# A change to a kernel

A Trainium2 kernel in raw Bass. Each change is traced through the code before it is run; then its result is given, and at the end why.

## The inputs

From the reference program:

~~~python
D_MODEL = 2048
BATCH = 1
SEQ = 256
DEPTH = 1
BLOCK = 128
N_BRANCH = 4
BRANCH_W = D_MODEL // 4
A_HEADS = 4
A_HD = BRANCH_W // (2 * A_HEADS)
B_WIDTH = BRANCH_W
B_BLOCKS = 8
B_CONV = 4
B_C = 8.0
C_HEADS = 4
C_HD = BRANCH_W // C_HEADS
D_HEADS = 8
D_KV = 2
D_GROUP = D_HEADS // D_KV
D_HD = BRANCH_W // D_HEADS
WINDOW = 128
D_FF = -(-8 * D_MODEL // (3 * 256)) * 256
IN_SIZES = (
    2 * A_HEADS * A_HD, 2 * A_HEADS * A_HD, 2 * A_HEADS * A_HD,
    B_WIDTH, B_WIDTH,
    C_HEADS * C_HD, C_HEADS * C_HD, C_HEADS * C_HD, C_HEADS,
    D_HEADS * D_HD, D_KV * D_HD, D_KV * D_HD,
    N_BRANCH * D_MODEL,
)
IN_COLS = sum(IN_SIZES)
RMS_EPS = 1e-6
NEG_INF = -1e30
BLK = 128
EPS = 1e-6
NEG = -1e30
TINY = 1e-30
FORCE = 1e4
A_DILATIONS = (1, 4, 16)
A_WINDOWS = (128, 512, 2048)
A_GROUPS = 3
A_HD_2 = 128
B_HEADS = 16
B_KV = 2
B_REP = B_HEADS // B_KV
B_HD = 64
CMP_LEN = 32
CMP_STRIDE = 16
CMP_HIDDEN = 128
SLC_LEN = 64
N_SEL = 16
WIN = 512
N_BRANCH_2 = 2
def setup_inputs(seed=0):
    out = dict(first_inputs(seed))
    for name, value in second_inputs(seed + 1).items():
        if name != "x":
            out[name + "_2"] = value
    return out
def setup_inputs(seed=0):
    import zlib
    import numpy as np
    out = dict(_drawn_inputs(seed))
    spreads = {}
    factors = {'b_gate': 5.916,
     'diff_lk1': 2.735,
     'diff_lq2': 2.823,
     'diff_subln': 3.683,
     'lru_ba': 8.0,
     'lru_bx': 8.0,
     'swa_sinks': 8.0,
     'norm_ffn': 2.813,
     'norm_mix_2': 6.435,
     'pe_cmp_k_2': 8.0,
     'norm_x_2': 8.0,
     'norm_mem_2': 8.0,
     'norm_ffn_2': 34.68,
     'norm_final_2': 32.313}
    for name, (base, spread) in spreads.items():
        noise = np.random.default_rng([zlib.crc32(name.encode()), seed]).standard_normal(out[name].shape)
        drawn = base * np.exp(spread * noise) if base else spread * noise
        out[name] = jnp.asarray(drawn.astype(out[name].dtype))
    for name, factor in factors.items():
        out[name] = (out[name] * factor).astype(out[name].dtype)
    return out
~~~

## The kernel

This version passes the check below. Parts that the changes do not touch are left out, as marked.

~~~python
from contextlib import ExitStack, contextmanager
from collections import defaultdict
import math
import numpy as np
import concourse.bass as bass
from concourse import mybir
F32 = mybir.dt.float32
BF16 = mybir.dt.bfloat16
F32R = mybir.dt.float32r
I32 = mybir.dt.int32
U32 = mybir.dt.uint32
ALU = mybir.AluOpType
ACT = mybir.ActivationFunctionType
AX = mybir.AxisListType
P = 128
D = 2048
T = 256
KC = D // P
DFF = 5632
FT = DFF // P
# ... lines 21 to 24 left out
HW = D // 2
# ... lines 26 to 45 left out
def weight_stream():
    full = D
    s = []
    def rows(name, tensor, at, n):
        s.append((name + "_a", 1, [(tensor, at + k, 0, full) for k in range(2)]))
        if n > 4:
            s.append((name, n // 4 - 1, [(tensor, at + 2 + k, 4, full) for k in range(4)]))
        s.append((name + "_z", 1, [(tensor, at + n - 2 + k, 0, full) for k in range(2)]))
# ... lines 54 to 63 left out
    rows("out", "w_out", 0, KC)
    s.append(("ffn", FT // 2, [(w, k, 2, full) for k in range(2) for w in ("w_ffn_gate", "w_ffn_up")]))
    rows("down", "w_ffn_down", 0, FT)
# ... lines 67 to 76 left out
    rows("out2", "w_out_2", 0, KC)
    s.append(("mem_kv", 1, [("w_xkv_2", b + k, 0, full) for k in range(4) for b in (4, 0)]))
    s.append(("cross", 1, [("w_xq_2", k, 0, full) for k in range(4)]))
    rows("xo", "w_xo_2", 0, 4)
    s.append(("pq", 4, [("w_pq_2", k, 4, full) for k in range(4)]))
    for half in range(2):
        e = half * HALF
        s.append((f"u{half}", HALF // 8, [("expert_u_2", e + k, 8, full) for k in range(8)]))
        rows(f"v{half}", "expert_v_2", e, HALF)
    return s
class Counts:
    def __init__(self, engine, sems, found):
        self.engine, self.sems, self.found = engine, sems, found
        self.n = defaultdict(int)
        self.turn, self.per, self.last = None, {}, None
        self.held = {}
    def at(self, key, more=0):
        v = self.n[key] + more
        per = self.per.get(key, 0)
        return v if self.turn is None or not per else self.turn * per + v
    def up(self, key):
        self.n[key] += 1
        self.last = key
# ... lines 100 to 104 left out
    def own(self):
        return self.sems[self.last], self.at(self.last)
    @contextmanager
    def loop(self, name, eng, turns):
        if self.engine == "PE":
            self.last = None
        if self.last is not None:
            eng.wait_ge(*self.own())
        if turns == 1:
            yield 0
            return
        start = dict(self.n)
        self.per, self.held, self.last = LOOP_COUNTS.get(self.engine + " " + name, {}), {}, None
        with eng.Fori(0, turns) as i:
            self.turn = i
            yield i
            if self.last is not None and self.engine != "PE":
                eng.wait_ge(*self.own())
        added = {k: v - start.get(k, 0) for k, v in self.n.items() if v != start.get(k, 0)}
        if added != self.per:
            self.found[self.engine + " " + name] = added
        for k, v in added.items():
            self.n[k] = start.get(k, 0) + turns * v
        self.turn, self.per, self.held = None, {}, {}
# ... lines 129 to 131 left out
LOOP_COUNTS = {
    "PE out": {"begun": 8, "got xkl_ready": 4},
    "PE ffn": {"full_a0": 1, "begun": 8, "full_a1": 1, "full_v4": 1, "full_v5": 1},
    "PE down": {"begun": 8, "got xkl_ready": 4},
    "PE out2": {"begun": 8, "got xkl_ready": 4},
    "PE mem_kv": {"full_h0": 2, "begun": 4, "full_h1": 2, "full_a2": 2},
    "PE pq": {"full_a0": 2, "begun": 8, "full_a1": 2, "full_v2": 2},
    "PE route0": {"full_v2": 2, "full_v3": 2, "full_v4": 2, "full_v5": 2, "got oh_ready": 16, "got lr_ready": 16},
    "PE u0": {"full_a0": 4, "begun": 16, "full_a1": 4},
    "PE v0": {"begun": 8, "got xkl_ready": 4},
    "PE route1": {"full_a2": 2, "full_a3": 2, "full_a4": 2, "full_a5": 2, "got oh_ready": 16, "got lr_ready": 16},
    "PE u1": {"full_a0": 4, "begun": 16, "full_a1": 4},
    "PE v1": {"begun": 8, "got xkl_ready": 4},
    "ACT out": {"hi": 8, "got land0": 1, "got land1": 1, "got land2": 1, "got land3": 1, "xkh_ready": 4},
    "ACT ffn": {"hi": 8, "got land0": 1, "got land1": 1, "got land2": 1, "got land3": 1, "free_a1": 1, "free_a0": 1, "gate_ready": 2},
    "ACT down": {"hi": 8, "got land0": 1, "got land1": 1, "got land2": 1, "got land3": 1, "xkh_ready": 4},
    "ACT out2": {"hi": 8, "got land0": 1, "got land1": 1, "got land2": 1, "got land3": 1, "xkh_ready": 4},
# ... lines 149 to 152 left out
    "ACT v0": {"hi": 8, "got land0": 1, "got land1": 1, "got land2": 1, "got land3": 1, "xkh_ready": 4},
    "ACT route1": {"free_a2": 2, "free_a3": 2, "free_a4": 2, "free_a5": 2},
    "ACT u1": {"hi": 16, "got land0": 2, "got land1": 2, "got land2": 2, "got land3": 2, "free_a1": 4, "free_a0": 4, "gate_ready": 8, "got gate_free": 8},
    "ACT v1": {"hi": 8, "got land0": 1, "got land1": 1, "got land2": 1, "got land3": 1, "xkh_ready": 4},
    "DVE out": {"lo": 8, "got land0": 1, "got land1": 1, "got land2": 1, "got land3": 1, "xkl_ready": 4, "got xkh_ready": 4},
    "DVE ffn": {"lo": 8, "got land0": 1, "got land1": 1, "got land2": 1, "got land3": 1, "got gate_ready": 2, "free_v4": 1, "free_v5": 1},
    "DVE down": {"lo": 8, "got land0": 1, "got land1": 1, "got land2": 1, "got land3": 1, "xkl_ready": 4, "got xkh_ready": 4},
    "DVE out2": {"lo": 8, "got land0": 1, "got land1": 1, "got land2": 1, "got land3": 1, "xkl_ready": 4, "got xkh_ready": 4},
# ... lines 161 to 164 left out
    "DVE v0": {"lo": 8, "got land0": 1, "got land1": 1, "got land2": 1, "got land3": 1, "xkl_ready": 4, "got xkh_ready": 4},
    "DVE route1": {"er_ready": 8, "oh_ready": 16},
    "DVE u1": {"lo": 16, "got land0": 2, "got land1": 2, "got land2": 2, "got land3": 2, "got gate_ready": 8, "gate_free": 8},
    "DVE v1": {"lo": 8, "got land0": 1, "got land1": 1, "got land2": 1, "got land3": 1, "xkl_ready": 4, "got xkh_ready": 4},
# ... lines 169 to 171 left out
def build(nc, dram, out):
# ... lines 173 to 176 left out
    with ctx:
        S = {}
# ... lines 179 to 183 left out
        sem("hi", "lo", "begun")
# ... lines 185 to 199 left out
        ps = ctx.enter_context(nc.psum_tensor("ps", [P, 8, 512], F32))
        hT = sb("hT", [P, KC, T])
        place("x2", 64, 128)
        x2 = sb("x2", [P, KC, 2, T], F32R)
        place("raw", 0, 128)
        xh, xl = x2[:, :, 0, :], x2[:, :, 1, :]
        raw = sb("raw", [P, RING, D])
        wh = sb("wh", [P, 4, HW], F32R)
        wl = sb("wl", [P, 4, HW], F32R)
# ... lines 209 to 213 left out
        ok_cmp = sb("ok_cmp", [P, 2, C_CMP])
        iota = sb("iota", [P, P])
        place("xk", 64, 128)
        xkh = sb("xkh", [P, 2, T], F32R)
        xkl = sb("xkl", [P, 2, T], F32R)
        rstd = sb("rstd", [P, T])
        small = sb("small", [P, 64])
        nmax = sb("nmax", [P, 8])
        ssum = sb("ssum", [P, 8])
        rinv = sb("rinv", [P, 8])
        arena0 = nc.sbuf_base + (64 - nc.sbuf_base) % 128
        arena_bytes = (nc.sbuf_usable_end - arena0) // 64 * 64 - 64
        def at(name, kb, shape, dt=F32):
            size = int(np.prod(shape[1:])) * (2 if dt == BF16 else 4)
            assert kb * 1024 + size <= arena_bytes, (name, kb, size, arena_bytes)
            return nc.alloc_sbuf_tensor_at(name, shape, dt, offset=arena0 + int(kb * 1024))
        y2 = at("y2", 0, [P, 16, 2, T], F32R)
        yh, yl = y2[:, :, 0, :], y2[:, :, 1, :]
        tmp = at("tmp", 32, [P, KC, T])
        xc = at("xc", 32, [P, 4, T])
        gg = at("gg", 36, [P, 4, T])
        rr = at("rr", 40, [P, 4, T])
        ii = at("ii", 44, [P, 4, T])
        wab = at("wab", 48, [P, 2, 4, P])
        aa = at("aa", 52, [P, 4, T])
        tt = at("tt", 56, [P, 4, T])
        xpad = at("xpad", 69, [P, T + 4])
        pr = at("pr", 32, [P, 4, 2, T])
        pt = at("pt", 40, [P, 4, 512])
        qs = at("qs", 48, [P, 3, T])
        ks = at("ks", 51, [P, 3, T])
        vs = at("vs", 54, [P, 6, 2, P])
        nd2 = at("nd2", 60, [P, 3, 2, T])
        triu = at("triu", 66, [P, 2, T])
        gln = at("gln", 68, [P, P])
        mscr = at("mscr", 71, [P, P])
        ysb = at("ysb", 69, [P, 2, P])
        vt = at("vt", 80, [P, T])
        cumq = at("cumq", 70.25, [P, 32])
        small_w = at("small_w", 9, [P, KC * 48])
        dist_i = at("dist_i", 66, [P, 2, T], I32)
        dist_m = at("dist_m", 68, [P, 2, T], I32)
        mask_f = at("mask_f", 76, [P, 2, T])
        w1 = [at("w1k", 24, [P, 16, P]), at("w1v", 16, [P, 16, P])]
        small_h = at("small_h", 76, [P, KC * 48], F32R)
        small_l = at("small_l", 12, [P, KC * 48], F32R)
        narrow = at("narrow", 70, [P, T])
        xw = at("xw", 72, [P, 2, 16, 2, C_CMP])
        kcx = at("kcx", 50, [P, 2, 2, T])
        kd = at("kd", 60, [P, 2, 2, T])
        kcd = at("kcd", 64, [P, 2, 16])
        vcd = at("vcd", 64.125, [P, 2, 64])
        w2 = at("w2", 8, [P, 2, P])
        hid_c = at("hid_c", 64.625, [P, 2, 2 * C_CMP])
        sc = at("sc", 65, [P, 2, 2, 16])
# ... lines 269 to 274 stand in the diff
        f_h = at("f_h", 81, [P, 4 * KC], F32R)
        f_l = at("f_l", 81.25, [P, 4 * KC], F32R)
        mix2 = at("mix2", 66, [P, KC, T])
        gt_b = at("gt_b", 24, [P, 8, T])
        gt_c = at("gt_c", 50, [P, 4, T])
        mtmp = at("mtmp", 56, [P, T])
        hidT = at("hidT", 0, [P, FT, T])
        gt2 = at("gt2", 48, [P, 2, T])
        memT = at("memT", 0, [P, KC, T])
        kx = at("kx", 56, [P, 4, T])
        vx = at("vx", 60, [P, 4, 2, P])
        yx = at("yx", 64, [P, 4, T])
        ag = at("ag", 0, [P, HALF, T])
        e1t = rstd
        e2t = at("e2t", 64, [P, T])
        gate_parts = at("gate_parts", 65, [P, 3, T], BF16)
        rest = at("rest", 66.5, [P, T])
        oh_l = at("oh_l", 68, [P, 2, 8, P], BF16)
        oh_r = at("oh_r", 72, [P, 2, 8, HALF], BF16)
        oh_g = at("oh_g", 74, [P, 2, 3, 8, HALF], BF16)
        gt3 = at("gt3", 79, [P, 2, T])
        keysT = at("keysT", 82, [P, 2, P])
        qt = at("qt", 80, [P, 2, T])
        svs = at("svs", 48, [P, 8, 4 * P])
        sv = at("sv", 78, [P, 4, P])
        sv2 = at("sv2", 64, [P, 4, P])
        vtop = at("vtop", 66, [P, 4, TOPK])
        itop = at("itop", 66.25, [P, 4, TOPK], U32)
        itf = at("itf", 66.5, [P, 4, TOPK])
        ctop = at("ctop", 66.75, [P, 2, TOPK])
        cidx = at("cidx", 67, [P, 2, TOPK], U32)
        cij = at("cij", 67.25, [P, 2, 2, TOPK], U32)
        cijf = at("cijf", 67.75, [P, 2, 2, TOPK])
        cand = at("cand", 69, [P, 2, 256])
        cand2 = at("cand2", 71, [P, 2, 256])
        eqb = at("eqb", 73, [P, 2, 256])
        etab = at("etab", 75, [P, 3, 2, P])
        def p_col(name, j=0, n=1):
            o, w = PARAMS[name]
            return par[:, o + j:o + j + n]
        def p_dyn(name, j):
            o, w = PARAMS[name]
            return par[:, bass.ds(j + o, 1)]
        def one(ap3):
            return ap3.rearrange("p o t -> p (o t)")
        def dyn(t, j):
            return t[:, j, :] if isinstance(j, int) else one(t[:, bass.ds(j, 1), :])
        def reg(b):
            return ps[:, b, 0:T]
        Y_AT = {1: 0, 0: 4, 2: 0, 3: 4}
        def gate_b(j):
            return gt_c[:, j - 8, :] if 8 <= j < 12 else gt_b[:, j % 12, :]
        UP_BANKS = ((4, 5), (2, 3))
        route_base = []
        marks = {}
# ... lines 330 to 334 left out
        def _(sp):
# ... lines 336 to 343 left out
            def send(chunk, turn, ordinal, slot):
                tensor, first, step, width = chunk
# ... lines 346 to 348 left out
                src = dram[tensor]
                if isinstance(first, tuple):
                    t0, n, c0, c1 = first
                    src = src[t0:t0 + n, :, c0:c1].rearrange("t p w -> p t w")
                    sp.dma_start(raw[:, slot, :].rearrange("p (t w) -> p t w", t=n), src).then_inc(S[f"land{slot}"], 16)
                    return
                idx = first + (step * turn if step else 0)
                src = src[idx] if isinstance(idx, int) else src[bass.ds(idx, 1)].rearrange("o p w -> (o p) w")
                sp.dma_start(raw[:, slot, 0:width], src).then_inc(S[f"land{slot}"], 16)
# ... lines 358 to 372 left out
        def _(pe):
            k = Counts("PE", S, found)
            mm = nc.tensor.matmul
            fresh = []
            def reserve(*banks):
                for b in banks:
                    for e in "av":
                        key = f"full_{e}{b}"
                        if k.held.get(key, 0) != k.n[key]:
                            hold(pe, S[f"free_{e}{b}"], k.at(key))
                            k.held[key] = k.n[key]
            def unit():
                pe.wait_ge(S["hi"], k.at("begun", 1))
                pe.wait_ge(S["lo"], k.at("begun", 1))
                return k.n["begun"] % 4
            def high():
                pe.wait_ge(S["hi"], k.at("begun", 1))
                return k.n["begun"] % 4
            def low():
                pe.wait_ge(S["lo"], k.at("begun"))
            def begin(ins, first):
                if first:
                    ins.then_inc(*k.up("begun"))
            def quarter(kc):
                if fresh and kc % 4 == 0:
                    pe.wait_ge(*fresh[kc // 4])
            def tile_T(b, reader="a"):
                reserve(b)
                o = reg(b)
                for kc0 in range(0, KC, 8):
                    j = high()
                    for kc in range(kc0, kc0 + 8):
                        quarter(kc)
                        c = slice(kc % 8 * P, (kc % 8 + 1) * P)
                        begin(mm(o, wh[:, j, c], xh[:, kc, :], start=kc == 0, stop=False), kc % 8 == 0)
                        mm(o, wh[:, j, c], xl[:, kc, :], start=False, stop=False)
                    low()
                    for kc in range(kc0, kc0 + 8):
                        c = slice(kc % 8 * P, (kc % 8 + 1) * P)
                        m = mm(o, wl[:, j, c], xh[:, kc, :], start=False, stop=kc == KC - 1)
                m.then_inc(*k.up(f"full_{reader}{b}"))
                fresh.clear()
            def turn_V(taken, b):
                reserve(taken, b)
                for i in range(2):
                    m = nc.tensor.transpose(ps[:, b, i * P:(i + 1) * P], vt[:, i * P:(i + 1) * P], ident[:])
                m.then_inc(*k.up(f"full_a{b}"))
            def parts_T(parts):
                kc = 0
                for b, y0, nk in parts:
                    reserve(b)
                    o = reg(b)
                    for n in range(nk):
                        if kc % 8 == 0:
                            j = unit()
                        c = slice(kc % 8 * P, (kc % 8 + 1) * P)
                        begin(mm(o, wh[:, j, c], yh[:, y0 + n, :], start=n == 0, stop=False), kc % 8 == 0)
                        mm(o, wh[:, j, c], yl[:, y0 + n, :], start=False, stop=False)
                        m = mm(o, wl[:, j, c], yh[:, y0 + n, :], start=False, stop=n == nk - 1)
                        kc += 1
                    m.then_inc(*k.up(f"full_v{b}"))
            def fill_gate(j):
                tile_T(0 if j % 2 else 1)
            def fill_mix(n, q):
                if q == 0:
# ... lines 438 to 445 stand in the diff
                    for t in range(t0, t0 + 8):
                        o = ps[:, t // 2, (t % 2) * T:(t % 2 + 1) * T]
# ... lines 448 to 454 stand in the diff
                        c = slice(t % 8 * P, (t % 8 + 1) * P)
                        m = mm(o, wl[:, j, c], xkh[:, x, :], start=False, stop=last,
                               skip_group_check=True)
                        if last and t % 2 == 1:
                            m.then_inc(*k.up(f"full_v{t // 2}"))
# ... lines 460 to 466 stand in the diff
                            rows(False, False)
                rows(False, False)
                rows(False, True)
            def sum_squares():
                reserve(0)
                for q in range(4):
                    pe.wait_ge(*k.next("sq_ready"))
                    for kc in range(4 * q, 4 * q + 4):
                        m = mm(ps[:, 0, 0:T], ones[:], tmp[:, kc, :], start=kc == 0, stop=kc == KC - 1)
                m.then_inc(*k.up("full_v0"))
            def normed_x():
                fresh.extend([k.next("xl_ready") for q in range(4)])
            def small_mm(b, width, wh_s, wl_s):
                reserve(b)
                pe.wait_ge(*k.next("small_lo"))
                for kc in range(KC):
                    c, o = slice(kc * width, (kc + 1) * width), ps[0:width, b, 0:T]
                    mm(o, wh_s[:, c], xh[:, kc, :], start=kc == 0, stop=False)
                    mm(o, wh_s[:, c], xl[:, kc, :], start=False, stop=False)
                    m = mm(o, wl_s[:, c], xh[:, kc, :], start=False, stop=kc == KC - 1)
                m.then_inc(*k.up(f"full_a{b}"))
            def small_turn(b, width, reader):
                reserve(b)
                for tq in range(2):
                    m = nc.tensor.transpose(ps[:, b, tq * 64:tq * 64 + width], narrow[0:width, tq * P:(tq + 1) * P],
                                            ident[0:width, 0:width])
                m.then_inc(*k.up(f"full_{reader}{b}"))
            def staged(*banks):
                reserve(*banks)
            def qk(b, q, key, lo=0, hi=P, more=None):
                reserve(b)
                for i in range(2):
                    o = ps[:, b, i * T:(i + 1) * T]
                    m = mm(o, q[lo:hi, i * P:(i + 1) * P], key[lo:hi, :], start=True, stop=more is None)
                    if more is not None:
                        m = more(o)
                m.then_inc(*k.up(f"full_v{b}"))
            BLOCKS = ((0, 0), (1, 0), (1, 1), (0, 1))
            def turn_probs(maps, n_blocks=3):
                for m in maps:
                    reserve(2 + m)
                    for n, (i, kt) in enumerate(BLOCKS[:n_blocks]):
                        ins = nc.tensor.transpose(ps[:, 2 + m, n * P:(n + 1) * P],
                                                  pr[:, m, i, kt * P:(kt + 1) * P], ident[:])
                    ins.then_inc(*k.up(f"full_a{2 + m}"))
            def pv_T(o, v, m, first, last):
                mm(o, v(0), pt[:, m, 0:T], start=first, stop=False, skip_group_check=True)
                return mm(o[:, P:T], v(1), pt[:, m, T:T + P], start=False, stop=last, skip_group_check=True)
            pe.wait_ge(S["table_ready"], 1)
            sum_squares()
            normed_x()
            for ct in range(4):
                tile_T(0, "v")
                tile_T(1)
                pe.wait_ge(*k.next("conv_ready"))
                if ct == 0:
                    pe.wait_ge(S["gates_in"], 16)
                for gate in range(2):
                    reserve(2 + gate)
                    mm(ps[:, 2 + gate, 0:T], wab[:, gate, ct, :], xc[:, ct, :], start=True,
                       stop=True).then_inc(*k.up(f"full_a{2 + gate}"))
            for h in range(4):
# ... lines 529 to 542 left out
                reserve(6)
                v = vs[:, h % 2]
                mm(ps[:, 6, 0:P], pt[:, 0, 0:P], v[:, 0, :], start=True, stop=True)
                mm(ps[:, 6, P:T], pt[:, 0, P:T], v[:, 0, :], start=True, stop=False)
                mm(ps[:, 6, P:T], pt[:, 0, T:T + P], v[:, 1, :], start=False,
# ... lines 548 to 550 left out
                reserve(6)
# ... lines 552 to 554 left out
            def less_cum(o):
                for st in range(2):
                    m = mm(o, cumq[:, 16 + st:17 + st].to_broadcast([P, P]), triu[:, st, :],
                           start=False, stop=st == 1)
                return m
            for h in range(4):
# ... lines 561 to 564 left out
                turn_V(0, 4)
                if h == 0:
                    small_turn(7, 4, "v")
                tile_T(0)
                if h == 0:
                    pe.wait_ge(*k.next("lsm_c"))
                    reserve(7)
                    for i in range(2):
                        for st in range(2):
                            m = mm(ps[:, 7, 4 * i:4 * i + 4], triu[:, st, i * P:(i + 1) * P],
                                   cumq[:, 8 + 4 * st:12 + 4 * st], start=st == 0, stop=st == 1)
                    m.then_inc(*k.up("full_v7"))
                fill_gate(4 * h)
                staged(0)
                pe.wait_ge(*k.next("cum_ready"))
                qk(2, qs[:, 0], ks[:, 0], more=less_cum)
                fill_gate(4 * h + 1)
                fill_gate(4 * h + 2)
                pe.wait_ge(*k.next("normed"))
                turn_probs([0])
                fill_gate(4 * h + 3)
                staged(2, 4)
                reserve(6)
                pv_T(ps[:, 6, 0:T], lambda kt: vs[:, h % 2, kt, :], 0, True, True).then_inc(*k.up("full_v6"))
                fill_mix(0, h)
            tile_T(0)
            tile_T(1)
            for pair in range(4):
                tile_T(0)
                if pair == 0:
                    turn_V(1, 4)
                fill_gate(4 * pair)
                staged(0)
                for hh in range(2):
                    qk(2 + hh, qs[:, 0], ks[:, 1 + pair // 2], 64 * hh, 64 * hh + 64)
                fill_gate(4 * pair + 1)
                fill_gate(4 * pair + 2)
                pe.wait_ge(*k.next("normed"))
                turn_probs([0, 1])
                fill_gate(4 * pair + 3)
                staged(2, 3, 4)
                reserve(6)
                g = pair // 2
                for hh in range(2):
                    m = pv_T(ps[64 * hh:64 * hh + 64, 6, 0:T], lambda kt: vs[:, 0, kt, 64 * g:64 * g + 64],
                             hh, True, True)
                m.then_inc(*k.up("full_v6"))
                fill_mix(2, pair)
            for q in range(4):
                for t in range(4):
                    fill_gate(4 * q + t)
                fill_mix(3, q)
            k.n["got y_ready"] = 16
            residual("out", KC)
# ... lines 619 to 629 stand in the diff
            normed_x()
            def dil_finish(hh):
                pe.wait_ge(*k.next("normed"))
                turn_probs([0, 1, 2])
                staged(2, 3, 4)
                reserve(6)
                for g in range(3):
                    m = pv_T(ps[:, 6, 0:T], lambda kt: vs[:, 3 * hh + g, kt, :], g, g == 0, g == 2)
                m.then_inc(*k.up("full_v6"))
            for h in range(4):
                for g in range(3):
                    c = 9 * h + 3 * g
                    tile_T(c % 2)
                    tile_T((c + 1) % 2)
                    turn_V(c % 2, 5)
                    tile_T(c % 2)
                    if h and g == 0:
                        dil_finish((h - 1) % 2)
                    staged(0, 1)
                    qk(2 + g, qs[:, g], ks[:, g])
            tile_T(0)
            tile_T(1)
            tile_T(0)
            dil_finish(1)
            tile_T(1)
            turn_V(0, 5)
            tile_T(0)
            tile_T(1)
            turn_V(0, 5)
            small_mm(7, 48, small_h, small_l)
            def compress(kv):
                pe.wait_ge(*k.next("cmp_in"))
                pe.wait_ge(S["wv_in" if kv else "wk_in"], 32)
                reserve(5)
                for i in range(16):
                    m = mm(ps[:, 5, 0:2 * C_CMP], w1[kv][:, i, :], xw[:, kv, i, :, :].rearrange("p g c -> p (g c)"),
                           start=i == 0, stop=i == 15)
                m.then_inc(*k.up("full_a5"))
            compress(0)
            tile_T(0)
            small_turn(7, 48, "a")
            pe.wait_ge(*k.next("cmp_hid"))
            pe.wait_ge(S["small_in"], 32)
            reserve(7)
            mm(ps[:, 7, 0:2 * C_CMP], w2[:, 0, :], hid_c[:, 0, :], start=True, stop=True).then_inc(*k.up("full_v7"))
            compress(1)
            tile_T(1)
            pe.wait_ge(*k.next("cmp_hid"))
            reserve(7)
            for g in range(2):
                m = mm(ps[0:C_CMP, 7, g * 64:g * 64 + 64], hid_c[:, 1, g * C_CMP:(g + 1) * C_CMP], w2[:, 1, 0:64],
                       start=True, stop=True)
            m.then_inc(*k.up("full_v7"))
            tile_T(0)
            tile_T(1)
            def nsa_turn():
                pe.wait_ge(*k.next("normed"))
                turn_probs([0, 1, 2, 3])
                reserve(7)
# ... lines 689 to 693 left out
            def nsa_values(g):
                reserve(6)
                for hh in range(2):
# ... lines 697 to 699 left out
                    m = mm(o, vcd[0:C_CMP, g, :], ptc[0:C_CMP, hh, :], start=False, stop=True,
                           skip_group_check=True)
                m.then_inc(*k.up("full_v6"))
            for pair in range(8):
# ... lines 704 to 711 left out
                reserve(6, 7)
                for hh in range(2):
                    for i in range(2):
                        m = mm(ps[:, 6 + hh, i * 16:i * 16 + C_CMP], qs[64 * hh:64 * hh + 64, 0, i * P:(i + 1) * P],
# ... lines 716 to 751 left out
            residual("out2", KC)
# ... lines 753 to 760 left out
            def cross_finish(h):
# ... lines 762 to 764 left out
                reserve(6)
                o = ps[:, 6, 0:T]
                mm(o, vx[:, h, 0, :], pt[:, 0, 0:T], start=True, stop=False, skip_group_check=True)
                mm(o[:, P:T], vx[:, h, 1, :], pt[:, 0, T:T + P], start=False, stop=False, skip_group_check=True)
                mm(o[:, 0:P], vx[:, h, 1, :], pt[:, 0, T + P:2 * T], start=False, stop=True,
                   skip_group_check=True).then_inc(*k.up("full_v6"))
# ... lines 771 to 777 left out
            residual("xo", 4)
            def route(b):
                reserve(b)
                for s in range(8):
                    o = ps[:, b, s * HALF:(s + 1) * HALF]
                    for part in range(3):
                        m = mm(o, oh_l[:, b % 2, s, :], oh_g[:, b % 2, part, s, :], start=part == 0, stop=part == 2)
# ... lines 785 to 788 left out
            with k.loop("pq", pe, 4):
                for h in range(2):
# ... lines 791 to 793 left out
                    reserve(2)
                    for i in range(2):
                        for side in range(2):
                            c = (2 * i + side) * P
                            m = mm(ps[:, 2, c:c + P], qt[:, side, i * P:(i + 1) * P], keysT[:, side, :],
                                   start=True, stop=True)
                    m.then_inc(*k.up("full_v2"))
            with k.loop("u0", pe, 8):
# ... lines 802 to 804 left out
            for n in range(3):
                reserve(3 + n)
# ... lines 807 to 810 left out
            with k.loop("route0", pe, 4):
# ... lines 812 to 816 left out
            residual("v0", HALF)
            route_base.append([k.at(f"full_a{2 + b}") for b in range(4)])
            with k.loop("route1", pe, 4):
# ... lines 820 to 824 left out
            with k.loop("u1", pe, 8):
                for b in range(8):
                    tile_T(b % 2)
            residual("v1", HALF)
            sum_squares()
        @block.scalar
        def _(act):
# ... lines 832 to 840 left out
            def half(free=False, width=HW):
# ... lines 842 to 845 left out
                if not free and u >= 4:
                    hold(act, S["begun"], k.at("hi", -2))
                c = u % 2 * HW
                f(wh[:, u % 4, 0:width], raw[:, ring, c:c + width], ACT.Copy).then_inc(*k.up("hi"))
# ... lines 850 to 874 left out
            def xsplit(src, n, begun):
                x = k.n["xkh_ready"] % 2
                hold(act, S["begun"], begun)
                f(xkh[:, x, :], dyn(src, n), ACT.Copy).then_inc(*k.up("xkh_ready"))
            def residual(src, name, n, more=True):
                act.wait_ge(*k.next("src_ready"))
                for j in range(2):
                    xsplit(src, j, k.at("hi", -4))
                if n > 4:
                    with k.loop(name, act, n // 4 - 1) as i:
                        for j in range(4):
                            split()
                            xsplit(src, i * 4 + (2 + j), k.at("hi", -3))
                for j in range(2):
                    split()
                    xsplit(src, n - 2 + j, k.at("hi", -3))
                if more:
                    split()
            def norm(src, arrived=None, parts=True):
                for q in range(4):
# ... lines 895 to 899 left out
                    f(tmp[:, c, :], src[:, c, :], ACT.Square).then_inc(*k.up("sq_ready"))
                act.wait_ge(*k.next("rs_var"))
                f(rstd[:], rstd[:], ACT.Sqrt).then_inc(*k.up("rs_std"))
                if parts:
                    for q in range(4):
                        c = slice(4 * q, 4 * q + 4)
                        act.wait_ge(*k.next("tmp_ready"))
                        f(xh[:, c, :], tmp[:, c, :], ACT.Copy).then_inc(*k.up("xh_ready"))
            def evac(b, dst, scale=None):
                take(b)
                src = ps[:, b, 0:T]
                if scale is None:
                    f(dst, src, ACT.Copy).then_inc(*k.up(f"free_a{b}"))
                else:
                    f(dst, src, ACT.Copy, scale=scale).then_inc(*k.up(f"free_a{b}"))
            def flat(t):
                return t.rearrange("p a b -> p (a b)")
            def exps(maps, joint=False):
                for m in maps:
                    for i in range(2):
# ... lines 920 to 922 left out
                        last = m == maps[-1] and i == 1
                        ins.then_inc(*k.up("exped" if last else "act"))
# ... lines 925 to 1005 left out
            for g in range(2):
                for h in range(2):
                    last = f(ks[64 * h:64 * h + 64, 1 + g, :], ps[64 * g:64 * g + 64, 0, 0:T], ACT.Copy)
                    last.then_inc(*k.up("free_a0" if g + h == 2 else "act"))
# ... lines 1010 to 1035 left out
            with k.loop("ffn", act, FT // 2) as i:
                for n in range(2):
# ... lines 1038 to 1040 left out
                    done_v(4 + n, i + (marks["ffn"][n] + 1))
            residual(hidT, "down", FT)
# ... lines 1043 to 1059 left out
            def spread(b, dst):
                for g in range(2):
                    for h in range(2):
                        last = f(dst[64 * h:64 * h + 64, g, :], ps[64 * g:64 * g + 64, b, 0:T], ACT.Copy)
                        last.then_inc(*k.up(f"free_a{b}" if g + h == 2 else "act"))
# ... lines 1065 to 1163 left out
            residual(mix2, "out2", KC)
# ... lines 1165 to 1183 left out
            residual(yx, "xo", 4)
            norm(hT)
            split(True)
            with k.loop("pq", act, 4):
                for h in range(2):
                    for side in range(2):
                        done(side)
                        evac(side, qt[:, side])
            with k.loop("u0", act, 8) as i:
                for j in range(8):
                    done(j % 2)
                    f(dyn(ag, i * 8 + j), ps[:, j % 2, 0:T], ACT.Gelu_apprx_tanh).then_inc(*k.up(f"free_a{j % 2}"))
            flag("a_ready")
            act.wait_ge(*k.next("top_m"))
            f(etab[:, 2], etab[:, 2], ACT.Exp).then_inc(*k.up("top_e"))
            residual(ag, "v0", HALF)
            for q in range(4):
                act.wait_ge(*k.next("h_ready"))
            split(True)
            with k.loop("route1", act, 4) as i:
                for b in range(8):
                    take(2 + b % 4)
                    f(ag[:, :, bass.ds(i * 64 + 8 * b, 8)], ps[:, 2 + b % 4, :].rearrange("p (s e) -> p e s", s=8),
                      ACT.Copy).then_inc(*k.up(f"free_a{2 + b % 4}"))
            own()
            f(small[:, 60:61], ones[:, 0:1], ACT.Copy).then_inc(*k.up("g_stored"))
            with k.loop("u1", act, 8):
                for j in range(8):
                    b = j % 2
                    done(b)
                    act.wait_ge(*k.next("gate_free"))
                    f(gt3[:, b, :], ps[:, b, 0:T], ACT.Gelu_apprx_tanh).then_inc(*k.up(f"free_a{b}"))
                    flag("gate_ready")
            residual(ag, "v1", HALF, more=False)
            norm(hT, parts=False)
        @block.vector
        def _(dve):
            k = Counts("DVE", S, found)
            v = nc.vector
            def own():
                dve.wait_ge(*k.own())
            def take(b):
                dve.wait_ge(S[f"full_v{b}"], k.at(f"free_v{b}", 1))
            def flag(key):
                own()
                v.memset(small[:, 63:64], 0.0).then_inc(*k.up(key))
            def step(ins):
                ins.then_inc(*k.up("dve"))
                own()
            def half(width=HW):
                u = k.n["lo"]
                ring = u // 2 % RING
                if u % 2 == 0:
                    dve.wait_ge(*k.next(f"land{ring}", 16))
                dve.wait_ge(S["hi"], k.at("lo", 1))
                c = u % 2 * HW
                v.tensor_tensor(wl[:, u % 4, 0:width], raw[:, ring, c:c + width], wh[:, u % 4, 0:width].bitcast(F32),
                                ALU.subtract).then_inc(*k.up("lo"))
# ... lines 1242 to 1256 stand in the diff
                            split()
                            xsplit(src, i * 4 + (2 + j))
                for j in range(2):
                    split()
                    xsplit(src, n - 2 + j)
                if more:
                    split()
                for b in range(8):
                    take(b)
                    h = hT[:, 2 * b:2 * b + 2, :]
                    v.tensor_tensor(h, h, ps[:, b, :].rearrange("p (a t) -> p a t", a=2),
                                    ALU.add).then_inc(*k.up(f"free_v{b}"))
                    if b % 2:
                        flag("h_ready")
            def norm(src, gain, dst=None):
                take(0)
                v.tensor_scalar(rstd[:], ps[:, 0, 0:T], 1.0 / D, EPS, ALU.mult, ALU.add)\
                    .then_inc(*k.up("free_v0"))
                flag("rs_var")
                dve.wait_ge(*k.next("rs_std"))
                step(v.reciprocal(rstd[:], rstd[:]))
                def lower(q):
                    c = slice(4 * q, 4 * q + 4)
                    dve.wait_ge(*k.next("xh_ready"))
                    v.tensor_tensor(xl[:, c, :], tmp[:, c, :], xh[:, c, :].bitcast(F32),
                                    ALU.subtract).then_inc(*k.up("xl_ready"))
                for q in range(4):
                    for kc in range(4 * q, 4 * q + 4):
                        o = tmp if dst is None else dst
                        v.scalar_tensor_tensor(o[:, kc, :], src[:, kc, :], p_col(gain, kc), rstd[:],
                                               ALU.mult, ALU.mult).then_inc(*k.up("dve"))
                    if dst is None:
                        flag("tmp_ready")
                        if q:
                            lower(q - 1)
                    elif dst is src:
                        flag("h_ready")
                if dst is None:
                    lower(3)
            def slope(i):
                return p_col("slopes", i) if isinstance(i, int) else p_dyn("slopes", i)
            def score(m, mask, slope_col):
                take(2 + m)
                v.scalar_tensor_tensor(pr[:, m], mask, slope_col, ps[:, 2 + m, :].rearrange("p (i s) -> p i s", i=2),
                                       ALU.mult, ALU.add).then_inc(*k.up(f"free_v{2 + m}"))
            def bring_max(n, key="scored"):
                own()
                v.tensor_reduce(nmax[:, 0:2 * n], pr[:, 0:n].rearrange("p m i s -> p (m i) s"), AX.X, ALU.max,
                                negate=True).then_inc(*k.up(key))
            def normalise(n, key="normed"):
                rows = pr[:, 0:n].rearrange("p m i s -> p (m i) s")
                v.tensor_tensor(rows, rows, rinv[:, 0:2 * n].unsqueeze(2).to_broadcast([P, 2 * n, T]),
                                ALU.mult).then_inc(*k.up(key))
            def take_y(b, n, lo=0):
                take(b)
                src = ps[:, b, 0:T]
                step(v.tensor_copy(dyn(yh, n), src))
                v.tensor_tensor(dyn(yl, n), src, dyn(yh, n).bitcast(F32), ALU.subtract).then_inc(*k.up(f"free_v{b}"))
# ... lines 1315 to 1506 left out
            with k.loop("ffn", dve, FT // 2) as i:
                for n in range(2):
# ... lines 1509 to 1512 left out
                    v.tensor_tensor(dyn(hidT, i * 2 + n), ps[:, 4 + n, 0:T], gt2[:, n, :],
                                    ALU.mult).then_inc(*k.up(f"free_v{4 + n}"))
            residual(hidT, "down", FT)
# ... lines 1516 to 1544 left out
            def blocks_in(kv, pe_name):
                for h in range(2):
                    r = slice(64 * h, 64 * h + 64)
                    src = kcx[r, kv].rearrange("p g (c b) -> p b g c", b=16)
                    for g in range(2):
                        v.tensor_tensor(xw[r, kv, :, g, :], src[:, :, g, h:h + C_CMP],
# ... lines 1551 to 1664 left out
            residual(mix2, "out2", KC)
# ... lines 1666 to 1686 left out
            residual(yx, "xo", 4)
            norm(hT, "norm_ffn_2")
            split()
            with k.loop("pq", dve, 4) as i:
                for h in range(2):
# ... lines 1692 to 1694 left out
                    v.tensor_copy(dyn(svs, i * 2 + h), ps[:, 2, :]).then_inc(*k.up("free_v2"))
# ... lines 1696 to 1698 left out
            def first8(rows, vals, n):
                own_then_max()
                for r in range(n):
                    v.max(vals[:, r, 0:8], rows[:, r, :]).then_inc(*k.up("dve"))
                own()
            def without8(rows, scratch, vals, idx, n):
                own_then_max()
                for r in range(n):
                    v.max_index(idx[:, r, 0:8], vals[:, r, 0:8], rows[:, r, :]).then_inc(*k.up("dve"))
                    v.match_replace(scratch[:, r, :], vals[:, r, 0:8], rows[:, r, :], -3e38).then_inc(*k.up("dve"))
# ... lines 1709 to 1735 left out
            def search(part, h):
                if part == 0:
                    v.tensor_copy(sv[:].rearrange("p r c -> p (r c)"), dyn(svs, h)).then_inc(*k.up("dve"))
# ... lines 1739 to 1770 left out
            with k.loop("u0", dve, 8) as h:
# ... lines 1772 to 1793 left out
            with k.loop("route0", dve, 4) as i:
# ... lines 1795 to 1804 left out
            residual(ag, "v0", HALF)
            split()
            step(v.tensor_scalar(e1t[:], e1t[:], float(HALF), None, ALU.subtract))
            with k.loop("route1", dve, 4) as i:
# ... lines 1809 to 1814 left out
            with k.loop("u1", dve, 8) as i:
                for j in range(8):
# ... lines 1817 to 1819 left out
                    a = dyn(ag, i * 8 + j)
                    v.tensor_tensor(a, a, gt3[:, b, :], ALU.mult).then_inc(*k.up("gate_free"))
            residual(ag, "v1", HALF, more=False)
# ... lines 1823 to 1825 left out
        def _(pool):
# ... lines 1827 to 1868 left out
            for phase, free, dst, src, landed in loads:
                if free:
                    pool.wait_ge(S["w1_free"], free)
                g.dma_start(dst, src).then_inc(S[landed], 16)
            for half in range(2):
                with k.loop(f"route{half}", pool, 4) as i:
# ... lines 1875 to 1888 left out
def layout(x):
# ... lines 1890 to 1892 left out
    arrays = {
# ... lines 1894 to 1901 left out
        "w_ffn_down": x["w_ffn_down"][0].reshape(FT, P, D),
# ... lines 1903 to 1948 left out
def kernel(**inputs):
# ... lines 1950 to 1953 left out
    dram = {name[3:]: nc.dram_tensor(name, a.shape, F32, kind="ExternalInput").ap() for name, a in arrays.items()}
# ... lines 1955 to 1959 left out
~~~

## The check

Each version is built for the chip and then run in the instruction-level simulator with its race detector on. The run must end, and the outputs must be finite and agree with the reference within bounds. A version can fail by a data race, a semaphore race, a deadlock, NaN or inf, wrong values, a read of memory that it has not written, or a refusal by the build. The simulator fills memory that was never written with NaN and refuses most reads of bytes that still belong to an earlier tile.

## Change 1, to the kernel above

~~~diff
--- before.py
+++ after.py
@@ -269,6 +269,8 @@
         pc = at("pc", 56, [P, 2, 2, P])
         ptc = at("ptc", 58, [P, 2, T])
         bg2 = at("bg2", 65.25, [P, 2, 48])
+        other = {name: at("other_" + name, kb + 0.0625, [P, T], F32R)
+                 for name, kb in (("out", 80), ("down", 80), ("out2", 24), ("xo", 80), ("v0", 80), ("v1", 80))}
         mix1 = at("mix1", 16, [P, KC, T])
         gt1 = at("gt1", 72, [P, 8, T])
         mtmp1 = at("mtmp1", 58, [P, T])
@@ -438,8 +440,9 @@
                     pe.wait_ge(S["y_ready"], {1: 4, 0: 8, 2: 12, 3: 16}[n])
                 parts_T([(b, Y_AT[n], 4) for b in (7, 4, 5, 3)])
                 marks["wb", n, q] = k.n["full_v3"]
-            def rows(first, last):
+            def rows(first, last, name=None):
                 x = k.n["got xkl_ready"] % 2
+                low_part = other[name][:] if name else xkl[:, x, :]
                 pe.wait_ge(*k.next("xkl_ready"))
                 for t0 in range(0, KC, 8):
                     j = high()
@@ -448,7 +451,7 @@
                         c = slice(t % 8 * P, (t % 8 + 1) * P)
                         begin(mm(o, wh[:, j, c], xkh[:, x, :], start=first and t % 2 == 0, stop=False,
                                  skip_group_check=True), t % 8 == 0)
-                        mm(o, wh[:, j, c], xkl[:, x, :], start=False, stop=False, skip_group_check=True)
+                        mm(o, wh[:, j, c], low_part, start=False, stop=False, skip_group_check=True)
                     low()
                     for t in range(t0, t0 + 8):
                         o = ps[:, t // 2, (t % 2) * T:(t % 2 + 1) * T]
@@ -460,7 +463,7 @@
             def residual(name, n):
                 reserve(*range(8))
                 rows(True, False)
-                rows(False, False)
+                rows(False, False, name)
                 if n > 4:
                     with k.loop(name, pe, n // 4 - 1):
                         for _ in range(4):
@@ -619,11 +622,23 @@
             sum_squares()
             normed_x()
             marks["ffn"] = k.n["full_v4"], k.n["full_v5"]
-            with k.loop("ffn", pe, FT // 2):
-                for f in range(2):
-                    reserve(4 + f)
-                    tile_T(f)
-                    tile_T(4 + f, "v")
+            def settle(b):
+                j = (k.n["begun"] - 1) % 4
+                reserve(b)
+                for n in range(6):
+                    mm(ps[:, b, 0:T], wh[:, j, 0:P], xh[:, 0, :], start=True, stop=True)
+                    mm(ps[:, b, 0:T], wh[:, j, 0:P], wl[:, j, 0:T], start=True, stop=True)
+            def gated(f, pause=False):
+                reserve(4 + f)
+                tile_T(f)
+                if pause:
+                    settle(6)
+                tile_T(4 + f, "v")
+            gated(0, True)
+            gated(1)
+            with k.loop("ffn", pe, FT // 2 - 1):
+                gated(0)
+                gated(1)
             residual("down", FT)
             sum_squares()
             sum_squares()
@@ -1242,15 +1257,15 @@
             def split(width=HW):
                 half()
                 half(width)
-            def xsplit(src, n):
+            def xsplit(src, n, name=None):
                 x = k.n["xkl_ready"] % 2
                 dve.wait_ge(*k.next("xkh_ready"))
-                v.tensor_tensor(xkl[:, x, :], dyn(src, n), xkh[:, x, :].bitcast(F32),
+                v.tensor_tensor(other[name][:] if name else xkl[:, x, :], dyn(src, n), xkh[:, x, :].bitcast(F32),
                                 ALU.subtract).then_inc(*k.up("xkl_ready"))
             def residual(src, name, n, more=True):
                 flag("src_ready")
-                for j in range(2):
-                    xsplit(src, j)
+                xsplit(src, 0)
+                xsplit(src, 1, name)
                 if n > 4:
                     with k.loop(name, dve, n // 4 - 1) as i:
                         for j in range(4):
~~~

### Trace

1. Hunks in order.
   - New dict `other`: six [P, T] F32R tensors of 1 KiB, at 80.0625 KiB (out, down, xo, v0, v1) and 24.0625 KiB (out2).
   - PE `rows` takes `name`; its low moving operand becomes `other[name]` or `xkl[:, x, :]`.
   - PE `residual` passes `name` for chunk 1.
   - PE ffn: trip 0 is peeled, `settle(6)` is added inside it (12 matmuls into bank 6), and the loop falls from 22 to 21 turns.
   - DVE `xsplit`/`residual`: chunk 1's low part is written to `other[name]`.

2. Bytes of `other` at 80.0625. The range is 80.0625 to 81.0625 KiB. Printed overlaps are `vt` (80 to 81), the first 64 bytes of `f_h` (81 to 81.25), `qt` (80 to 82), `gt3[:, 1]` (80 to 81) and `mix2` (66 to 82). `gt1` ends at 80, `oh_g` is 6 KiB from 74 and ends at 80, `sv` ends at 80, and `keysT` starts at 82. The arena already holds `keysT` to 84, so the assertion holds.

3. Does a live tensor share those bytes in any residual?
   - out: `f_h` serves the small matmul of the C branch and `vt` is last turned in the D pair loop at `turn_V(1, 4)`. Both PE reads precede the fill_mix matmuls whose outputs DVE takes before `flag("src_ready")`. Nothing is live.
   - down: the source `hidT` is 44 KiB from 0 and `gt2` is 48 to 50. No overlap; `mix2` belongs to the later layer.
   - xo: the source `yx` is 64 to 68. `qt` is written only in the pq loop, by ACT after `done(side)`, hence after PE tiles that follow the whole xo residual in PE order.
   - v0: the source `ag` is 64 KiB from 0. PE read `qt` in the pq loop, and DVE copies those scores out before u0. `gt3` is first written in u1, behind `done(b)` on PE tiles after v0.
   - v1: `gt3[:, 1]` is last read by DVE at `v.tensor_tensor(a, a, gt3[:, b, :], ALU.mult)`, on the same in-order engine. `residual` then runs `flag`, whose `own()` waits for that instruction's increment before the new write.

4. Bytes for out2: 24.0625 to 25.0625. The source `mix2` covers 66 to 82, which explains the other address. The range lies in `w1k` (24 to 32) and `gt_b[0]`, `gt_b[1]`. `w1k` is read by `compress(0)`, and its bytes are already reused by `gt_b`. For gate 12, `gate_b` gives `gt_b[12 % 12]`, entry 0 again, so the question is whether its reader is done. The mix lines of that phase are left out. The mix must be finished before `flag("src_ready")`, since chunk 0 of `mix2` is split straight after it, and a gate is an input to the mix. `memT` ends at 16 and `tmp` starts at 32, so neither early loads of memT nor the next norm touches the range. No printed line breaks it.

5. Writer and reader of `other[name]`. DVE writes it in `xsplit(src, 1, name)` and increments `xkl_ready`. PE chunk 1 runs `pe.wait_ge(*k.next("xkl_ready"))` before `mm(o, wh[:, j, c], low_part, ...)`. Chunk 0 consumes count 1 and chunk 1 count 2 on both sides. Do the parities disagree? Chunk counts are 16, 44, 16, 4, 64, 64, all even, so `x` is 0 for chunk 0 and 1 for chunk 1; `xkh[:, 1]` still pairs with it. Chunk 3 writes `xkl[:, 1]` with the unchanged `xkh_ready` wait and reads it under the same index. A skipped use of that slot leaves no reader of stale bytes: inside the loop and in the tail, `rows` is called without a name, as `xsplit` is.

6. For "xo", n = 4: the loop is absent and the four calls are named only at chunk 1. All six residual names are keys of `other`. The write is F32R from two F32 SBUF inputs, both starting at partition 0, so the Trainium skill's VectorE warning about differing quadrants does not apply. The start is a multiple of 64 bytes, and the [P, 256] moving operand has the shape of `xkl[:, x, :]`.

7. Can two residuals collide on the 80.0625 range? DVE's write for xo needs `down`'s PE reads finished. DVE took the banks filled by all of down's matmuls (`take(b)` for b in 0..7) before. The Trainium skill states that MATMULs complete in program order, so `full_v7` covers the reads. The same holds for v0 after xo and v1 after v0.

8. The peeled ffn trip. `gated(0, True)` and `gated(1)` do four tile_T calls of two units each: begun rises by 8, full_a0, full_a1, full_v4, full_v5 by 1. That equals one turn of `"PE ffn"`. In the loop `at` gives `turn * per + n` with n already 8 higher: turn 0 waits hi at start + 9, turn 20 at start + 169 for its first unit, and the last unit is start + 176 = 22 × 8. Weight stream, ACT and DVE still run 22 turns, so totals agree. Slot numbers `begun % 4` shift by 8, which is 0 mod 4. The added dict equals `LOOP_COUNTS`, and `n[k] = start + 21 * v` ends at the former total.

9. `marks["ffn"]` is still taken before the first gated call, so ACT's `i + (marks["ffn"][n] + 1)` for i = 0 matches the peeled tile. The `fresh` waits now run once, at the first tile; later tiles read the same finished xh and xl. `k.loop` resets `held`, so the loop's first reserve waits afresh, `free_a0` at start + 1 on turn 0, which ACT supplies on its own turn 0. No cycle arises.

10. `settle(6)`: `reserve(6)` waits for free counts. Bank 6 was last filled by residual "out", and DVE increments `free_v6` in `for b in range(8)` before the norm that precedes ffn. The wait is met and no reader of bank 6 remains. No full count is raised, so nobody reads the scratch result. The next bank 6 write is residual "down", whose chunk 0 has `start=first and t % 2 == 0`; t = 12 clears the bits of the whole bank and t = 13 then overwrites. No residue enters the sum.

11. Are `wh[:, j]` and `wl[:, j]` still held while settle reads them? After tile_T, begun = B and j is the slot of unit B − 1. Its low pass waited `lo >= B`, so `wl[:, j]` is written. The slot is rewritten by unit B + 3, where ACT holds for `begun >= (B + 3) − 2 = B + 1`. That increment rides on the first matmul of unit B, issued after all 12 settle matmuls; matmuls complete in program order. DVE's rewrite of `wl` waits `hi >= lo + 1`, later still. Both reads are protected.

12. Legality of settle: stationary [P, 128] F32R, moving `xh[:, 0, :]` and `wl[:, j, 0:T]` of 256 F32R columns, output 256 fp32 in one bank. Each matmul is its own closed group. No engine other than TensorE touches bank 6 then; ACT reads banks 0 and 1 and DVE banks 4 and 5. xh is rewritten only after a norm beyond residual "down".

13. Weighing. Counts, slots and bank state all close on printed lines. The riskiest new access is the settle read of `wl[:, j]`, closed by `hold(act, S["begun"], k.at("hi", -2))`. Some doubt remains over `gt_b` at out2, whose mix lines are left out. The forecast is a pass.

Verdict before the run: it passes the check (chance of passing: 90 in 100).

### Result

The version failed with a data race.

~~~text
RaceCondition: Single-core race (core 0)
WRITE(wh) without proper synchronization with prior op READ(wh) which is PE instruction #6752, but this WRITE is only synchronized with PE instructions through #6740.
Prior Instruction I-8823 :  PE Matmult out=[dt.float32@ps_set+3072:[[4096, 128], [1, 256]]] in=[dt.float32r@wl_set+1024:[[4096, 128], [1, 256]], dt.float32r@wh_set+1024:[[4096, 128], [1, 128]]] start_tensor_calc=True stop_tensor_calc=True tile_size=(128, 128) tile_position=(0, 0) 
Current Instruction I-20752 : ACT Activation wait:S[full_a0]>=R[Activation_tmp_20749] out=[dt.float32r@wh_set+1024:[[4096, 128], [1, 1024]]] in=[dt.float32@raw_set+1024:[[8192, 128], [1, 1024]], 0, 1, 0] func=ActivationFunctionType.Copy  update:S[hi]++1
~~~

## Trying a fix

The READ is a `settle(6)` matmul: `ps_set+3072` is 6 × 512, bank 6, and `wh_set+1024` and `wl_set+1024` are slot 1, so `j` is 1. The gap from PE #6740 to #6752 is 12, the length of `settle`; #6740 is therefore likely the gate tile's last matmul, which raises `full_a0`. The WRITE is ACT refilling slot 1 behind a wait on `full_a0`. Step 11 relied on `hold(act, S["begun"], ...)`, but `if not free and u >= 4` skips it for a free half; the left-out ffn lines likely call it so, since `full_a0` used to end the tile's reads. DVE's refill of `wl` waits only for `hi`, so that read is exposed too. `settle` needs operands which `full_a0` does not release. `xh` and `xl` stay until a norm beyond residual "down", and using them leaves ACT's waits and the pause's place unchanged.

~~~diff
--- before.py
+++ after.py
@@ -624,9 +624,8 @@
             marks["ffn"] = k.n["full_v4"], k.n["full_v5"]
             def settle(b):
-                j = (k.n["begun"] - 1) % 4
                 reserve(b)
                 for n in range(6):
-                    mm(ps[:, b, 0:T], wh[:, j, 0:P], xh[:, 0, :], start=True, stop=True)
-                    mm(ps[:, b, 0:T], wh[:, j, 0:P], wl[:, j, 0:T], start=True, stop=True)
+                    mm(ps[:, b, 0:T], xh[:, 0, 0:P], xh[:, 0, :], start=True, stop=True)
+                    mm(ps[:, b, 0:T], xh[:, 0, 0:P], xl[:, 0, :], start=True, stop=True)
             def gated(f, pause=False):
                 reserve(4 + f)
~~~

The twelve matmuls no longer touch `wh` or `wl`, so `full_a0` again ends the tile's reads. The preceding `tile_T(f)` waited for every `xl_ready`, and a later norm rewrites `xh` and `xl` only after later PE work. Shapes, dtype, bank 6, counts and space stay the same. The risk left is a second fault in the later `other` buffers, above all out2 over `gt_b`, whose mix lines are left out. Chance of passing: 88 in 100.

The patched version passed the check.

The run confirms that giving `settle` operands outside the weight ring removes the reported race, with all twelve matmuls and their place between the tiles kept; the patched version was not run on a chip. It is a cure and adds no wait. Given up are the reads of `wh` and `wl`. The `wl` race was not shown separately, and the free call in the left-out ffn lines remains a guess. No other printed place needs the mend.

## Why change 1 failed

A refill of a ring slot must be ordered after the slot's last read, as the message requires. Of PE's own instructions, a wait on a full count covers only those issued up to the matmul that carries it. Before the change `m.then_inc(*k.up(f"full_{reader}{b}"))` stood on the tile's last matmul, so every slot read came before it.

On a chip only scratch could change: `settle` raises no full count, and `rows` in "down" restarts bank 6 with `start=first and t % 2 == 0`, which by the Trainium skill clears the bank's bits. The weights ACT writes stay intact, so only the checker objects.

The trace in hindsight. Step 11 went wrong, and step 13 rested the pass on its line. The arithmetic is right for a held refill, but the condition just above the hold was never quoted. The parameter `free=False` and calls such as `split(True)` show that some refills may skip the hold. The question left unasked was what those refills rely on. The message names it for this write: the refill waits for `full_a0`, which `tile_T` raises before `settle` starts.

The claim in step 11 that the `wl` rewrite is safe because it waits on `hi` falls with it: a matching race on `wl` is likely, but no run showed it.

Step 2 misstates one end: `keysT` is [P, 2, P] in F32, 1 KiB from 82, so it ends at 83, not 84; the assertion still holds. The patched version keeps the edits on `other` and the peeled trip, and it passed with them.

To carry over. When reads of a ring slot are added after the increment that reports a tile finished, check every refill path of that slot, including any with a flag that skips the usual hold, against that increment.
